# A change to a kernel

A Trainium2 kernel in raw Bass. Each change is traced through the code before it is run; then its result is given, and at the end why.

## The inputs

From the reference program:

~~~python
D_MODEL = 2048
BATCH = 1
SEQ = 256
DEPTH = 1
DEC_BATCH = 8
DEC_SEQ = 8
PAST_LEN = 2048
PAGE_SIZE = 128
SSM_EXPAND = 2
D_INNER = SSM_EXPAND * D_MODEL
SSM_HEAD_DIM = 64
SSM_HEADS = D_INNER // SSM_HEAD_DIM
SSM_GROUPS = 8
SSM_STATE = 128
SSM_CONV = 4
SSM_CHUNK = 128
XBC_DIM = D_INNER + 2 * SSM_GROUPS * SSM_STATE
SC_DIM = D_MODEL
SC_CONV = 3
D_FF = 5632
FFN_CONV = 3
PLE_DIM = 256
EPS = 1e-6
IN_SPLITS = (D_INNER, XBC_DIM, SSM_HEADS, SC_DIM, SC_DIM, SC_DIM, D_MODEL, D_MODEL)
IN_DIM = sum(IN_SPLITS)
kernel_name = "hybrid_ssd_shortconv_convffn_step"
_drawn_inputs = setup_inputs
def setup_inputs(seed: int = 0) -> dict:
    key = jax.random.key(seed)
    ks = iter(jax.random.split(key, 48))
    f32 = jnp.float32
    def nrm(shape, scale=1.0):
        return jax.random.normal(next(ks), shape, f32) * scale
    def gain(shape):
        return 1.0 + nrm(shape, 0.05)
    log_dt = jax.random.uniform(next(ks), (DEPTH, SSM_HEADS), f32,
                                minval=math.log(1e-3), maxval=math.log(1e-1))
    dt0 = jnp.exp(log_dt)
    dt_bias = dt0 + jnp.log(-jnp.expm1(-dt0))
    a_log = jnp.log(jax.random.uniform(next(ks), (DEPTH, SSM_HEADS), f32, minval=1.0, maxval=16.0))
    return {
        'x_prompt': nrm((BATCH, SEQ, D_MODEL)),
        'x_sample': nrm((DEC_BATCH, DEC_SEQ, D_MODEL)),
        'state_ssm': nrm((DEPTH, DEC_BATCH, SSM_HEADS, SSM_HEAD_DIM, SSM_STATE), 0.1),
        'state_ssm_conv': nrm((DEPTH, DEC_BATCH, SSM_CONV - 1, XBC_DIM)),
        'state_short_conv': nrm((DEPTH, DEC_BATCH, SC_CONV - 1, SC_DIM)),
        'state_ffn_conv': nrm((DEPTH, DEC_BATCH, FFN_CONV - 1, D_FF)),
        'p_prompt': nrm((DEPTH, BATCH, SEQ, PLE_DIM)),
        'p_sample': nrm((DEPTH, DEC_BATCH, DEC_SEQ, PLE_DIM)),
        'norm_mix': gain((DEPTH, D_MODEL)),
        'w_in': nrm((DEPTH, D_MODEL, IN_DIM), D_MODEL ** -0.5),
        'ssm_conv_w': nrm((DEPTH, SSM_CONV, XBC_DIM), 0.5),
        'ssm_conv_b': nrm((DEPTH, XBC_DIM), 0.02),
        'ssm_dt_bias': dt_bias,
        'ssm_a_log': a_log,
        'ssm_d': gain((DEPTH, SSM_HEADS)),
        'ssm_norm': gain((DEPTH, D_INNER)),
        'w_ssm_out': nrm((DEPTH, D_INNER, D_MODEL), D_INNER ** -0.5),
        'sc_conv_w': nrm((DEPTH, SC_CONV, SC_DIM), SC_CONV ** -0.5),
        'w_sc_out': nrm((DEPTH, SC_DIM, D_MODEL), SC_DIM ** -0.5),
        'w_o': nrm((DEPTH, D_MODEL, D_MODEL), D_MODEL ** -0.5),
        'norm_ffn': gain((DEPTH, D_MODEL)),
        'w_ffn_gate': nrm((DEPTH, D_MODEL, D_FF), D_MODEL ** -0.5),
        'w_ffn_up': nrm((DEPTH, D_MODEL, D_FF), D_MODEL ** -0.5),
        'ffn_conv_w': nrm((DEPTH, FFN_CONV, D_FF), FFN_CONV ** -0.5),
        'ffn_conv_b': nrm((DEPTH, D_FF), 0.02),
        'w_ffn_down': nrm((DEPTH, D_FF, D_MODEL), D_FF ** -0.5),
        'norm_ple': gain((DEPTH, D_MODEL)),
        'w_ple': nrm((DEPTH, PLE_DIM, D_MODEL), PLE_DIM ** -0.5),
        'w_ple_gate': nrm((DEPTH, D_MODEL, D_MODEL), D_MODEL ** -0.5),
        'norm_final': gain((D_MODEL,)),
    }
def setup_inputs(seed=0):
    import zlib
    import numpy as np
    out = dict(_drawn_inputs(seed))
    spreads = {}
    factors = {'ssm_d': 4.308, 'ffn_conv_b': 6.966, 'norm_ple': 8.0}
    for name, (base, spread) in spreads.items():
        noise = np.random.default_rng([zlib.crc32(name.encode()), seed]).standard_normal(out[name].shape)
        drawn = base * np.exp(spread * noise) if base else spread * noise
        out[name] = __import__('jax').numpy.asarray(drawn.astype(out[name].dtype))
    for name, factor in factors.items():
        out[name] = (out[name] * factor).astype(out[name].dtype)
    return out
~~~

## The kernel

This version passes the check below. Parts that the changes do not touch are left out, as marked.

~~~python
import concourse.bass as bass
from concourse import mybir
from contextlib import ExitStack
F32 = mybir.dt.float32
F32R = mybir.dt.float32r
ALU = mybir.AluOpType
ACT = mybir.ActivationFunctionType
P = 128
DM = 2048
SEQ = 256
NB, LB = 8, 8
NS = NB * LB
NT = SEQ + NS
DI = 4096
HEADS, HD, GROUPS, NST = 64, 64, 8, 128
HPG = HEADS // GROUPS
XBC = DI + 2 * GROUPS * NST
DFF = 5632
PLE = 256
EPS = 1e-6
KM = DM // P
K_X, K_SC, K_F = 4, 3, 3
# ... lines 23 to 30 left out
PW = 1024
RING = 4
AHEAD = 3
def padded(taps):
    first = SEQ + taps - 1
    step = LB + taps - 1
    return first, step, first + NB * step
PARAMS = {}
# ... lines 39 to 42 left out
    PARAMS[_name] = (_n, _rows)
    _n += _rows
N_PARAMS = _n
PARAM_BLOCKS = -(-N_PARAMS // P)
PARAM_SOURCE = {"cx": "ssm_conv_w", "cxb": "ssm_conv_b", "gy": "ssm_norm", "g1": "norm_mix",
                "cs": "sc_conv_w", "g2": "norm_ffn", "cf": "ffn_conv_w", "cfb": "ffn_conv_b",
                "g3": "norm_ple"}
# ... lines 50 to 55 left out
        self.per = sum(pieces_of(s) for s in steps)
# ... lines 57 to 63 left out
        head = x(0, 1, 2) + [("dtab", 0)] + x(3, 4, 5)
    else:
        head = x(0, 1) + [("norm", 0)] + x(2, 3, 4) + OUT8 + x(5)
# ... lines 67 to 90 left out
    Seg("ssm", 0, 0, 1, ssm_steps(True)),
    Seg("ssm", 0, 1, GROUPS, ssm_steps(False), "ssm"),
# ... lines 93 to 110 left out
def hybrid_decoder(nc, ins, outs, scratch):
    ctx = ExitStack()
    with ctx:
        def sem(name):
            return ctx.enter_context(nc.semaphore(name))
        def fixed(name, shape, dt=F32):
            return ctx.enter_context(nc.sbuf_tensor(name, shape, dt))
        def region():
            return ExitStack()
        raw = [fixed(f"raw{s}", [P, PW]) for s in range(RING)]
        whi = [fixed(f"whi{s}", [P, PW], F32R) for s in range(RING)]
        wlo = [fixed(f"wlo{s}", [P, PW], F32R) for s in range(RING)]
        n_hi = fixed("n_hi", [P, KM, NT], F32R)
        n_lo = fixed("n_lo", [P, KM, NT], F32R)
# ... lines 125 to 128 left out
        ident = fixed("ident", [P, P])
        ones = fixed("ones", [P, P])
        tri = fixed("tri", [P, P])
        after = fixed("after", [P, P])
        tri_s = fixed("tri_s", [NS, NS + NB])
        after_s = fixed("after_s", [NS, NS])
        ptab = fixed("ptab", [P, N_PARAMS])
# ... lines 136 to 139 left out
        rstd = fixed("rstd", [P, NT])
# ... lines 141 to 144 left out
        ssm = region()
        def s1(name, shape, dt=F32):
            return ssm.enter_context(nc.sbuf_tensor(name, shape, dt))
        N_KC = 13
        heads_tab = s1("heads_tab", [P, GROUPS, N_KC, HPG])
        hvec = s1("hvec", [HEADS, 3])
        dcol = s1("dcol", [P, HEADS // 2])
        xstate = s1("xstate", [P, NB * (K_X - 1), XBC // P])
        pro = region()
        def s0(name, shape, dt=F32):
            return pro.enter_context(nc.sbuf_tensor(name, shape, dt))
        xrow = s0("xrow", [P, 3, DM])
        xt0 = s0("xt0", [P, KM, NT])
# ... lines 158 to 165 stand in the diff
        zs = s1("zs", [P, 4, NT])
        xpad_mem = s1("xpad", [P, 2 * WX + 10])
        xpad = [xpad_mem[:, i * WX:i * WX + WX + 9] for i in range(2)]
        cv = s1("cv", [P, 2, WX])
# ... lines 170 to 186 left out
        gd = s1("gd", [P, 4])
        ssm.close()
        post = region()
        def s2(name, shape, dt=F32):
            return post.enter_context(nc.sbuf_tensor(name, shape, dt))
        acc_b = s2("acc_b", [P, KM, NT])
        xt = s2("xt", [P, KM, NT])
# ... lines 194 to 203 left out
        nt = s2("nt", [P, 2, 4, NT])
# ... lines 205 to 211 left out
        yrow = [free_b[:, 0:DM], free_b[:, DM:2 * DM], nt[:].rearrange("p a b c -> p (a b c)")[:, 0:DM]]
        gain_rows = s2("gain_rows", [P, DM])
# ... lines 214 to 226 stand in the diff
        WINDOW = NS - SHIFT * (NB - 1)
        N_CONSTS, DVE_LINKS = 8, {"ssm": 34, "sc": 8, "mix": 4, "ffn": 8, "ple": 4}
        flat3 = "p a b -> p (a b)"
        xst, sst = xstate[:].rearrange(flat3), sstate[:].rearrange(flat3)
# ... lines 231 to 237 stand in the diff
        N_PARAM_LOADS = 2 + sum(1 for row, rows in PARAMS.values() for b in range(PARAM_BLOCKS)
                                if max(row, b * P) < min(row + rows, b * P + P))
# ... lines 240 to 242 left out
        raw_loaded = [sem(f"raw_loaded{s}") for s in range(RING)]
        hi_split = sem("hi_split")
        lo_split = sem("lo_split")
# ... lines 246 to 251 left out
        x_loaded = [sem(f"x_loaded{i}") for i in range(4)]
        params_loaded, cols_loaded = sem("params_loaded"), sem("cols_loaded")
        ident_ready, consts_ready, zeroed = sem("ident_ready"), sem("consts_ready"), sem("zeroed")
        x_turned, x_kept_a, x_kept_v = sem("x_turned"), sem("x_kept_a"), sem("x_kept_v")
# ... lines 256 to 261 stand in the diff
        dt_turned, a_kept, dt_sums, dt_decay, heads_ready = (
            sem("dt_turned"), sem("a_kept"), sem("dt_sums"), sem("dt_decay"), sem("heads_ready"))
# ... lines 264 to 292 left out
        def wait(eng, s, value):
            if not isinstance(value, int) or value > 0:
                eng.wait_ge(s, value)
        def first_piece(seg, it):
            return seg.piece0 + (it - seg.start) * seg.per
        def at(i, n=1, size=1):
            return slice(i * size, (i + n) * size) if isinstance(i, int) else bass.ds(i * size, n * size)
# ... lines 300 to 312 left out
        def walk(eng, visit, own=None, links=None):
# ... lines 314 to 373 left out
        def tail_blocks():
            for table, first, rows, _ in TAILS:
                flat = table[:].rearrange("p i k t -> p (i k t)")
# ... lines 377 to 383 left out
        def tail_stores():
            for _, first, rows, name in TAILS:
                n_prompt = rows // (NB + 1)
                for out_name, lo, hi in ((name + "_prompt", 0, n_prompt), (name + "_sample", n_prompt, rows)):
                    dst = outs[out_name][0].rearrange("b k (t f) -> (b k t) f", f=P)
# ... lines 389 to 409 left out
        def _(sp):
            x_rows = ins["x_prompt"][0].rearrange("(c p) d -> p c d", p=P)
            for i in range(4):
                cols = slice(i * DM // 4, (i + 1) * DM // 4)
# ... lines 414 to 429 stand in the diff
                    slot = (seg.piece0 + pos) % RING
                    if pos % 2 == 0:
                        wait(sp, lo_split, base + pos + 1 - RING + 1)
# ... lines 433 to 440 stand in the diff
            sp.wait_ge(tails_stored, 16 * len(list(tail_stores())))
            sp.wait_ge(y_stored, 16 * 3)
        def raw_count(seg, it, pos):
            return 16 * ((seg.piece0 + pos) // RING + 1) + 16 * (seg.per // RING) * (it - seg.start)
# ... lines 445 to 456 left out
                pos += pieces_of(step)
        @block.scalar
# ... lines 459 to 475 stand in the diff
                    wait(act, multiplied, n - RING + 1)
                    activate(whi[slot][:], raw[slot][:], copy).then_inc(hi_split, 1)
            def load_pair(g, q):
                row = (HPG * g + 2 * q) * HD
# ... lines 480 to 506 stand in the diff
                activate(dst, xt[:, 2 * i:2 * i + 2, :], ACT.Square).then_inc(sq_ready, 1)
            def last_squares(it, half):
                i = 2 * it + half
                act.wait_ge(ple_added, 2 * i + 2)
                act.wait_ge(sq_added, ADDED[4] + i)
                activate(sq_pair[half], final[:, 2 * half:2 * half + 2, :], ACT.Square).then_inc(sq_ready, 1)
# ... lines 513 to 516 left out
            def fin(seg, it, j, outs_end):
# ... lines 518 to 521 left out
                activate(c_hi[:, j, :], chunk[:, j, :], copy).then_inc(c_hi_ready, 1)
            def silu_x(g, i):
                act.wait_ge(conv_done, 6 * g + i + 1)
                wait(act, yg_ready, 4 * (g - 1) + (i + 1 if i < 4 else 4))
                dst = xs[:, i, :] if i < 4 else bc[:, i - 4, :]
                activate(dst[:, 0:SEQ], prompt_of(cv[:, i % 2], K_X), ACT.Silu)
                activate(dst[:, SEQ:NT].rearrange("p (b l) -> p b l", l=LB), samples_of(cv[:, i % 2], K_X),
                         ACT.Silu).then_inc(xs_ready, 1)
            def tasks(seg, it, step, pos, outs_end):
# ... lines 531 to 543 stand in the diff
                        act.dma_start(fsrow[:, 0:5, :], ffn_past[0:5 * P].rearrange("(r p) f -> p r f", p=P)
                                      ).then_inc(ftab_loaded, 16)
# ... lines 546 to 550 left out
                    if j == 5:
                        act.wait_ge(pe_kept, 1)
                        activate(peT_hi[:], pef, copy).then_inc(pe_hi, 1)
                    squares(2, j)
                elif kind == "out" and seg.name == "ffnend":
# ... lines 556 to 561 left out
                    if j == 6:
                        act.wait_ge(tail_kept, N_TAIL_BLOCKS)
                        for dst, src in tail_stores():
                            act.dma_start(dst, src).then_inc(tails_stored, 16)
                    if j == 7:
                        with nc.allow_non_contiguous_dma(reason="one row to all partitions"):
                            act.dma_start(gain_rows[:], ins["norm_final"].rearrange("(a n) -> a n", a=1)
                                          .broadcast_to([P, DM])).then_inc(gains_loaded, 16)
                    squares(3, j)
                elif kind == "rms":
                    rms(j)
# ... lines 573 to 579 stand in the diff
                    activate(heads_tab[:, :, 3:5, :].rearrange("p g c h -> p c g h"),
                             ps[:, 5, 0:2 * HEADS].rearrange("p (c g h) -> p c g h", c=2, g=GROUPS), ACT.Exp)
                    activate(heads_tab[0:NS, :, 5, :],
                             ps[0:NS, 5, 2 * HEADS:3 * HEADS].rearrange("p (g h) -> p g h", g=GROUPS), ACT.Exp)
                    activate(heads_tab[:, :, 12, :],
                             ps[:, 6, 0:HEADS].rearrange("p (g h) -> p g h", g=GROUPS), ACT.Exp).then_inc(dt_decay, 1)
                elif kind == "unit" and step[1] == "x":
                    act.wait_ge(multiplied, pw(seg, it, pos + 1))
# ... lines 588 to 594 stand in the diff
                    unit_ps = ps[:, j % 2, :]
                    activate(prompt_of(xpad[j % 2], K_X, K_X - 1), unit_ps[:, 0:SEQ], copy)
                    activate(samples_of(xpad[j % 2], K_X, K_X - 1),
                             unit_ps[:, SEQ:NT].rearrange("p (b l) -> p b l", l=LB), copy).then_inc(xpad_filled, 1)
                    if j:
                        silu_x(g, j - 1)
                elif kind == "unit" and step[1] == "z":
                    if j == 0:
                        silu_x(g, 5)
                        wait(act, vs_done, g)
# ... lines 605 to 610 left out
                elif kind == "ssd2":
                    for quad in range(5):
                        act.wait_ge(q_min, 5 * g + quad + 1)
                        part = wm[:, quad, :] if quad < 4 else wm[0:NS, quad, :]
# ... lines 615 to 692 left out
                elif kind == "end":
# ... lines 694 to 697 left out
                    for c in range(2):
                        act.wait_ge(y_gained, 3 * (KM // 4 - 1))
                        part = yrow[c][:, 0:DM - 512]
                        activate(part, part, copy, scale=rms_t[:, c:c + 1]).then_inc(y_scaled_a, 1)
                    for c in range(3):
# ... lines 703 to 706 left out
                        dst = (outs["y_prompt"][0, c * P:(c + 1) * P, :] if c < 2
# ... lines 708 to 713 left out
        def _(dve):
            own = Own(dve, dve_own)
            v = nc.vector
            tt, ts, stt = v.tensor_tensor, v.tensor_scalar, v.scalar_tensor_tensor
            MUL, ADD, SUB = ALU.mult, ALU.add, ALU.subtract
            def split_lo(seg, it, step, pos):
                for slot, n, p_ in split_steps(seg, it, step, pos):
                    dve.wait_ge(hi_split, n + 1)
                    tt(wlo[slot][:], raw[slot][:], whi[slot][:].bitcast(F32), SUB).then_inc(lo_split, 1)
            def mean_square(n):
                dve.wait_ge(sq_summed, SUMS[n])
# ... lines 725 to 747 stand in the diff
                tt(c_lo[:, j, :], chunk[:, j, :], c_hi[:, j, :].bitcast(F32), SUB).then_inc(c_ready, 1)
            def taps(dst, pad, weights, bias, n):
                own(ts(dst, pad[:, 0:n], weights[0], bias, MUL, ADD) if bias is not None
# ... lines 751 to 768 left out
            def quad_min(g, quad):
# ... lines 770 to 772 left out
                for i in range(n):
                    h = (4 * (quad % 2) if quad < 4 else 0) + i
                    last = ts(wm[0:rows, quad, i * width:(i + 1) * width],
                              ps[0:rows, bank, i * width:(i + 1) * width],
                              hcol[0:rows, 6 + c, h:h + 1], 0.0, SUB, ALU.min)
                last.then_inc(q_min, 1)
            def tasks(seg, it, step, pos, outs_end):
# ... lines 780 to 808 stand in the diff
                    own(ts(w[3], w[2], 2.0, None, ADD))
                    own(v.reciprocal(w[3], w[3]))
                    own(tt(w[3], w[2], w[3], MUL))
# ... lines 812 to 819 left out
                    ts(w[1], w[0], hvec[:, 2:3], -1.0, MUL, MUL).then_inc(dt_done, 1)
# ... lines 821 to 989 left out
                elif kind == "end":
                    dve.wait_ge(sq_summed, SUMS[4])
                    for rows, cols in ((P, slice(0, 2)), (NS, slice(2, 3))):
                        mean = rms_t[0:rows, cols]
# ... lines 994 to 997 left out
                    for c in range(3):
                        rows = P if c < 2 else NS
                        scale = rms_t[0:rows, c:c + 1]
                        if c == 2:
                            dve.wait_ge(y_gained, 3 * (KM // 4 - 1))
                            part = yrow[c][0:rows, 0:DM - 512]
# ... lines 1004 to 1011 left out
        def _(pool):
            g_ = nc.gpsimd
# ... lines 1014 to 1022 left out
            g_.affine_select(out=after[:], in_=after[:], compare_op=ALU.is_gt, fill=0.0, base=0,
                             pattern=[[-1, P]], channel_multiplier=1).then_inc(consts_ready, 1)
            own = Own(pool, pool_own)
# ... lines 1026 to 1033 left out
            own(g_.affine_select(out=last8, in_=last8, compare_op=ALU.is_ge, fill=0.0, base=LB - 1,
                                 pattern=[[LB, NB]], channel_multiplier=-1))
            own(g_.affine_select(out=tri_s[:, 0:NS], in_=tri_s[:, 0:NS], compare_op=ALU.is_ge, fill=0.0, base=0,
# ... lines 1037 to 1042 stand in the diff
                wait(pool, before, tile_n - 1)
                g_.tensor_copy(samples_of(pad, taps, 0, taps - 1),
                               state[:, :, at(t)].rearrange("p (b k) a -> p b (k a)", b=NB)).then_inc(past, 1)
# ... lines 1046 to 1049 left out
            def tasks(seg, it, step):
                kind, j = step[0], step[-1]
                g = it if seg.name == "ssm" else GROUPS
# ... lines 1053 to 1059 stand in the diff
                                g_.memset(xpad[i][:, 0:K_X - 1], 0.0)
                        wait(pool, conv_done, 6 * g)
                        conv_tab = ptab[:, PARAMS["cx"][0]:PARAMS["cx"][0] + (K_X + 1) * (XBC // P)].rearrange(
# ... lines 1063 to 1069 left out
                                  xpast, xtail_kept, j, 6 * g + j, conv_done)
                    if j == 2:
# ... lines 1072 to 1078 stand in the diff
                elif kind == "ssd1":
                    wait(pool, f_ready, 4 * g)
                    gy = PARAMS["gy"][0]
                    g_.tensor_copy(gnrm[:], ptab[:, at(gy + 4 * g, 4)]).then_inc(gnrm_ready, 1)
                elif kind == "pair":
                    pool.wait_ge(ea_exp, 2 * g + j // 2 + 1)
                    pool.wait_ge(h0_loaded[j % 2], 16 * (2 * g + j // 2 + 1))
                    wait(pool, hn_stored[j % 2], 16 * (2 * g + j // 2))
                    for half in range(2):
                        b = slice(4 * half, 4 * half + 4)
                        g_.tensor_tensor(hn[j % 2][:, b, :], h0[j % 2][:, b, :],
                                         ea[:, j, P + NS + 4 * half:P + NS + 4 * half + 4].unsqueeze(2)
                                         .broadcast_to([P, 4, P]), ALU.mult).then_inc(hd_done, 1)
# ... lines 1092 to 1145 left out
        def _(pe):
            mm, turn = nc.tensor.matmul, nc.tensor.transpose
# ... lines 1148 to 1151 left out
            def piece_ready(seg, it, pos):
                wait(pe, lo_split, first_piece(seg, it) + pos + 1)
                return (seg.piece0 + pos) % RING
            def token_rows(c):
                return slice(c * P, c * P + (P if c < 2 else NS))
            def bank_free(seg, it, step):
                kind, j = step[1], step[-1]
                g = it
                early = seg.start == 0 and j < 2
# ... lines 1161 to 1166 stand in the diff
                        wait(pe, z_ready, 4 * g)
                    else:
                        wait(pe, xpad_filled, 6 * g + j - 1)
# ... lines 1170 to 1231 left out
            def rms_sum(n):
# ... lines 1233 to 1235 left out
                last.then_inc(sq_summed, 1)
            def turn_rows(it):
                pe.wait_ge(ple_added, 4 * it)
                for c in range(3):
                    rows = P if c < 2 else NS
# ... lines 1241 to 1253 stand in the diff
                    for n in range(6):
                        rows = P if n < 5 else 64
                        last = turn(ps[:, 2 + n // 4, (n % 4) * P:(n % 4) * P + rows], fsrow[0:rows, n, :],
# ... lines 1257 to 1287 left out
            def tasks(seg, it, step, pos):
                kind, j = step[0], step[-1]
# ... lines 1290 to 1316 stand in the diff
                        pe.wait_ge(out_added, 8 * (seg.chunk0 + it - 1) + j - 1)
                    slot = piece_ready(seg, it, pos)
# ... lines 1319 to 1323 left out
                    for t in range(2):
                        for kk in range(4):
                            cols = slice(kk * 256 + t * P, kk * 256 + t * P + P)
# ... lines 1327 to 1329 left out
                elif kind == "ple":
# ... lines 1331 to 1339 left out
                    for t in range(4):
                        if j % 2 and t == 3:
                            pe.wait_ge(var_ready, 2 + j // 2)
                        for kk in range(2):
                            cols = slice(kk * 512 + t * P, kk * 512 + t * P + P)
                            last = three(ps[:, 4 * (j % 2) + t, 0:NT], whi[slot][:, cols], wlo[slot][:, cols],
                                         peT_hi[:, kk, :], peT_lo[:, kk, :], kk == 0, kk == 1)
                    last.then_inc(multiplied, 1)
# ... lines 1348 to 1353 stand in the diff
                            rows = P if c < 2 else NS
                            last = turn(ps[0:rows, bank, c * HEADS:(c + 1) * HEADS], wm[0:HEADS, i, token_rows(c)],
                                        ident[0:HEADS, 0:HEADS])
# ... lines 1357 to 1365 left out
                    mm(ps[:, 6, 0:HEADS], ones[:], dta(1, P), start=False, stop=True).then_inc(dt_sums, 1)
# ... lines 1367 to 1389 left out
                elif kind == "ssd2":
# ... lines 1391 to 1399 left out
                    for half in range(2):
                        for i in range(2):
                            q = 2 * half + i
                            c0 = i * (P + NS + NB)
                            for h in range(2):
                                dst = ps[h * HD:(h + 1) * HD, 6 + half, :]
# ... lines 1406 to 1491 left out
def kernel(**inputs):
# ... lines 1493 to 1497 left out
    arrays, ins, outs = {}, {}, {}
# ... lines 1499 to 1501 left out
        ins[name] = nc.dram_tensor(f"in_{name}", a.shape, _mybir.dt.from_np(a.dtype), kind="ExternalInput").ap()
    for name, shape in _OUTS:
        outs[name] = nc.dram_tensor(f"out_{name}", shape, F32, kind="ExternalOutput").ap()
    scratch = nc.dram_tensor("residual", (P, KM, NT), F32, kind="Internal").ap()
# ... lines 1506 to 1508 left out
~~~

## The check

Each version is built for the chip and then run in the instruction-level simulator with its race detector on. The run must end, and the outputs must be finite and agree with the reference within bounds. A version can fail by a data race, a semaphore race, a deadlock, NaN or inf, wrong values, a read of memory that it has not written, or a refusal by the build. The simulator fills memory that was never written with NaN and refuses most reads of bytes that still belong to an earlier tile.

## Change 1, to the kernel above

~~~diff
--- before.py
+++ after.py
@@ -158,8 +158,15 @@
         prow = s0("prow", [P, PARAM_BLOCKS, P])
         xsrow = s0("xsrow", [P, 9, P])
         ssrow = s0("ssrow", [P, 2, P])
-        sq0 = s0("sq0", [P, 2, 4, NT])
-        nt0 = s0("nt0", [P, 2, 4, NT])
+        xg = s0("xg", [P, KM, NT])
+        sq_a = s0("sq_a", [P, 512])
+        sq_v = s0("sq_v", [P, 512])
+        ssq = s0("ssq", [P, 3, 4])
+        ms = s0("ms", [P, 3])
+        rcol = s0("rcol", [P, 3])
+        grow = s0("grow", [KM, P])
+        drow = s0("drow", [P, HEADS])
+        g1col = s0("g1col", [P, KM])
         pro.close()
         xs = s1("xs", [P, 4, NT])
         bc = s1("bc", [P, 2, NT])
@@ -214,13 +221,14 @@
         rms_t = s2("rms_t", [P, 3])
         post.close()
         ps = ctx.enter_context(nc.psum_tensor("ps", [P, 8, 512], F32))
-        RMS_BANK, VS_BANK, DT_BANK = (None, 3, 7, 7, 7), 2, 7
+        RMS_BANK, VS_BANK, DT_BANK = (None, 6, 7, 7, 7), 2, 7
+        X_BANKS = 6
         final = chunk
         sq_pair = [sig_b[:], cmul[:]]
-        SQUARES = (None, 0, 4, 12, 20)
+        SQUARES = (None, 0, 0, 8, 16)
         ADDED = (None, 0, 0, 7, 14)
         OUTS_BEFORE = (None, 0, 8 * C_F, 8 * (C_F + N_F))
-        SUMS = (None, 4, 5, 6, 7)
+        SUMS = (None, 0, 1, 2, 3)
         QUADS = ((0, 7), (0, 2), (1, 3), (1, 4), (2, 5))
         HN_BANKS = (7, 2)
         SHIFT = 3
@@ -231,7 +239,7 @@
         TAB_COPIES = [(ptab[:, 0:512], 512), (ptab[:, 512:N_PARAMS], N_PARAMS - 512),
                       (xst[:, 0:512], 512), (xst[:, 512:1024], 512), (xst[:, 1024:1152], 128),
                       (sst[:, 0:256], 256)]
-        TAB_BANKS = (0, 1, 2, 4, 5, 6)
+        TAB_BANKS = (2, 3, 4, 5, 6, 1)
         TAB_SOURCES = [[(prow[:, b, :], P) for b in range(4)], [(prow[0:N_PARAMS - 512, 4, :], N_PARAMS - 512)],
                        [(xsrow[:, b, :], P) for b in range(4)], [(xsrow[:, b, :], P) for b in range(4, 8)],
                        [(xsrow[:, 8, :], P)], [(ssrow[:, b, :], P) for b in range(2)]]
@@ -256,6 +264,9 @@
         tab_turned, tab_kept = sem("tab_turned"), sem("tab_kept")
         x_saved, x_back = sem("x_saved"), sem("x_back")
         sq_ready, sq_added = sem("sq_ready"), sem("sq_added")
+        g1_loaded, g1_turned, g1_kept = sem("g1_loaded"), sem("g1_turned"), sem("g1_kept")
+        xsq_a, xsq_v, rstd_spread = sem("xsq_a"), sem("xsq_v"), sem("rstd_spread")
+        xg_a, xg_v = sem("xg_a"), sem("xg_v")
         sq_summed, var_ready, ysum_ready = sem("sq_summed"), sem("var_ready"), sem("ysum_ready")
         rstd_ready, n_full, n_hi_ready, n_ready = sem("rstd_ready"), sem("n_full"), sem("n_hi_ready"), sem("n_ready")
         dt_min, dt_exp, a_exp, dt_done = sem("dt_min"), sem("dt_exp"), sem("a_exp"), sem("dt_done")
@@ -414,16 +425,6 @@
                 sp.dma_start(xrow[:, 0:2, cols], x_rows[:, :, cols]).then_inc(x_loaded[i], 16)
                 sp.dma_start(xrow[0:NS, 2, cols], ins["x_sample"].rearrange("b l d -> (b l) d")[:, cols]
                              ).then_inc(x_loaded[i], 16)
-            for block_i in range(PARAM_BLOCKS):
-                for name, (row, rows) in PARAMS.items():
-                    lo, hi = max(row, block_i * P), min(row + rows, block_i * P + P)
-                    if lo < hi:
-                        src = ins[PARAM_SOURCE[name]]
-                        src = src if len(src.shape) == 1 else src[0]
-                        flat = src.rearrange("k n -> (k n)") if len(src.shape) == 2 else src
-                        sp.dma_start(prow[lo - block_i * P:hi - block_i * P, block_i, :],
-                                      flat[(lo - row) * P:(hi - row) * P].rearrange("(r f) -> r f", f=P)
-                                      ).then_inc(params_loaded, 16)
             def visit(seg, it):
                 base = first_piece(seg, it)
                 for pos, block_of_w, width in pieces(seg, it):
@@ -433,8 +434,13 @@
                         sp.sem_inc(loads_let_go, 1)
                     sp.dma_start(raw[slot][:].rearrange("p (k n) -> p k n", n=width),
                                  block_of_w).then_inc(raw_loaded[slot], 16)
+                    if seg.name == "ssm" and seg.start == 0 and pos == 0:
+                        sp.dma_start(xsrow[:], ins["state_ssm_conv"][0].rearrange("b k (t f) -> (b k t) f", f=P)
+                                     .rearrange("(r p) f -> p r f", p=P)).then_inc(params_loaded, 16)
+                        sp.dma_start(ssrow[:], ins["state_short_conv"][0].rearrange("b k (t f) -> (b k t) f", f=P)
+                                     .rearrange("(r p) f -> p r f", p=P)).then_inc(params_loaded, 16)
             walk(sp, visit)
-            sp.wait_ge(x_saved, 16)
+            sp.wait_ge(x_saved, 16 * 4)
             sp.wait_ge(hfin_stored, 16 * GROUPS)
             for i in range(2):
                 sp.wait_ge(hn_stored[i], 16 * GROUPS * 2)
@@ -459,17 +465,17 @@
         def _(act):
             own = Own(act, act_own)
             copy, activate = ACT.Copy, nc.scalar.activation
-            act.dma_start(xsrow[:], ins["state_ssm_conv"][0].rearrange("b k (t f) -> (b k t) f", f=P)
-                          .rearrange("(r p) f -> p r f", p=P)).then_inc(params_loaded, 16)
-            act.dma_start(ssrow[:], ins["state_short_conv"][0].rearrange("b k (t f) -> (b k t) f", f=P)
-                          .rearrange("(r p) f -> p r f", p=P)).then_inc(params_loaded, 16)
-            with nc.allow_non_contiguous_dma(reason="a few columns of one value per head"):
-                act.dma_start(hvec[:, 0:1], ins["ssm_dt_bias"][0].rearrange("(h a) -> h a", a=1)).then_inc(cols_loaded, 16)
-                act.dma_start(hvec[:, 1:2], ins["ssm_a_log"][0].rearrange("(h a) -> h a", a=1)).then_inc(cols_loaded, 16)
-                for half in range(2):
-                    d_half = ins["ssm_d"].rearrange("a (q two) -> two a q", two=2)[half]
-                    act.dma_start(dcol[half * HD:half * HD + HD, :],
-                                  d_half.broadcast_to([HD, HEADS // 2])).then_inc(cols_loaded, 16)
+            act.dma_start(grow[:], ins["norm_mix"][0].rearrange("(r f) -> r f", f=P)).then_inc(g1_loaded, 16)
+            for block_i in range(PARAM_BLOCKS):
+                for name, (row, rows) in PARAMS.items():
+                    lo, hi = max(row, block_i * P), min(row + rows, block_i * P + P)
+                    if lo < hi:
+                        src = ins[PARAM_SOURCE[name]]
+                        src = src if len(src.shape) == 1 else src[0]
+                        flat = src.rearrange("k n -> (k n)") if len(src.shape) == 2 else src
+                        act.dma_start(prow[lo - block_i * P:hi - block_i * P, block_i, :],
+                                      flat[(lo - row) * P:(hi - row) * P].rearrange("(r f) -> r f", f=P)
+                                      ).then_inc(params_loaded, 16)
             def split_hi(seg, it, step, pos):
                 for slot, n, p_ in split_steps(seg, it, step, pos):
                     wait(act, raw_loaded[slot], raw_count(seg, it, p_))
@@ -480,27 +486,47 @@
                 act.dma_start(h0[q % 2][:], ins["state_ssm"][0].rearrange("b h p n -> (h p) b n")[at(row, P)]
                               ).then_inc(h0_loaded[q % 2], 16)
             def rms(n):
-                if n == 1:
-                    for h in range(4):
-                        wait(act, x_kept_v, 2 * h + 2)
-                        wait(act, x_kept_a, 2 * h + 2)
-                        wait(act, sq_summed, h - 1)
-                        activate(sq0[:, h % 2], xt0[:, 4 * h:4 * h + 4, :], ACT.Square).then_inc(sq_ready, 1)
-                    for i in range(AHEAD):
-                        act.wait_ge(raw_loaded[i], 16)
-                        activate(whi[i][:], raw[i][:], copy).then_inc(hi_split, 1)
                 act.wait_ge(var_ready, n)
                 activate(rstd[:], var[:], ACT.Sqrt).then_inc(rstd_ready, 1)
                 if n in (2, 3):
                     keep_ple(2 * n - 3)
                 for h in range(4):
                     act.wait_ge(n_full, 4 * (n - 1) + h + 1)
-                    activate(n_hi[:, 4 * h:4 * h + 4, :], (nt0 if n == 1 else nt)[:, h % 2], copy
-                             ).then_inc(n_hi_ready, 1)
+                    activate(n_hi[:, 4 * h:4 * h + 4, :], nt[:, h % 2], copy).then_inc(n_hi_ready, 1)
+            def first_split(i):
+                act.wait_ge(raw_loaded[i], 16)
+                activate(whi[i][:], raw[i][:], copy).then_inc(hi_split, 1)
+            def start():
+                act.wait_ge(consts_ready, 1)
+                activate(rcol[:, 0:1], ones[:, 0:1], ACT.Sqrt)
+                for i in range(4):
+                    act.wait_ge(x_loaded[i], 32)
+                    wait(act, xsq_a, i)
+                    activate(sq_a[:], xrow[:, 1, i * 512:(i + 1) * 512], ACT.Square,
+                             accum_out=ssq[:, 1, i:i + 1]).then_inc(xsq_a, 1)
+                    if i == 0:
+                        act.wait_ge(g1_kept, 1)
+                    if i == 3:
+                        act.wait_ge(var_ready, 1)
+                        activate(rcol[:, 0:2], ms[:, 0:2], ACT.Sqrt)
+                        activate(rcol[0:NS, 2:3], ms[0:NS, 2:3], ACT.Sqrt).then_inc(rstd_ready, 1)
+                    for k in (4 * i, 4 * i + 2):
+                        act.wait_ge(x_turned, k + 1)
+                        activate(xt0[:, k, :], ps[:, k % X_BANKS, 0:NT], copy).then_inc(x_kept_a, 1)
+                    for k in (4 * i + 1, 4 * i + 3):
+                        act.wait_ge(x_kept_v, k // 2 + 1)
+                        activate(xg[:, k, :], xt0[:, k, :], copy, scale=g1col[:, k:k + 1]).then_inc(xg_a, 1)
+                first_split(0)
+                first_split(1)
+                for h in range(4):
+                    act.wait_ge(n_full, h + 1)
+                    activate(n_hi[:, 4 * h:4 * h + 4, :], xg[:, 4 * h:4 * h + 4, :], copy).then_inc(n_hi_ready, 1)
+                    if h == 0:
+                        first_split(2)
             def squares(n, i):
                 act.wait_ge(out_added, OUTS_BEFORE[n] - 8 + i + 1)
                 if i == 0:
-                    act.wait_ge(sq_summed, SUMS[n - 1])
+                    wait(act, sq_summed, SUMS[n - 1])
                 if i >= 3:
                     act.wait_ge(sq_added, ADDED[n] + i - 2)
                 dst = sq_sum[:] if i == 0 else sq_pair[i % 2]
@@ -531,13 +557,7 @@
                 kind, j = step[0], step[-1]
                 g = it if seg.name == "ssm" else GROUPS
                 if kind == "start":
-                    for k in range(0, KM, 2):
-                        act.wait_ge(x_turned, k + 1)
-                        activate(xt0[:, k, :], ps[:, k % 8, 0:NT], copy).then_inc(x_kept_a, 1)
-                    act.wait_ge(x_kept_v, 8)
-                    act.wait_ge(x_kept_a, 8)
-                    act.dma_start(scratch, xt0[:]).then_inc(x_saved, 16)
-                    rms(1)
+                    start()
                 elif kind == "out" and seg.name == "mixend":
                     if j == 0:
                         act.wait_ge(f_ready, 4 * C_F)
@@ -573,7 +593,7 @@
                 elif kind == "unit" and step[1] == "dt":
                     act.wait_ge(dt_min, 1)
                     activate(wm[0:HEADS, 2, 0:NT], wm[0:HEADS, 1, 0:NT], ACT.Exp).then_inc(dt_exp, 1)
-                    act.wait_ge(cols_loaded, 16 * 4)
+                    act.wait_ge(cols_loaded, 16 * 3)
                     activate(hvec[:, 2:3], hvec[:, 1:2], ACT.Exp).then_inc(a_exp, 1)
                 elif kind == "dtab":
                     act.wait_ge(dt_sums, 1)
@@ -588,7 +608,8 @@
                     wait(act, conv_done, 6 * g + j - 1)
                     wait(act, xtail_kept, 6 * g + j - 1)
                     if seg.start == 0 and j == 0:
-                        act.wait_ge(x_saved, 16)
+                        act.wait_ge(x_saved, 16 * 4)
+                        act.wait_ge(tab_kept, len(TAB_COPIES))
                     if j == 0:
                         load_pair(g, 0)
                         load_pair(g, 1)
@@ -725,23 +746,74 @@
                 own(ts(var[:], ps[:, RMS_BANK[n], 0:NT], 1.0 / DM, EPS, MUL, ADD))
                 v.reciprocal(var[:], var[:]).then_inc(var_ready, 1)
             def rms(n):
-                src, full = (xt0, nt0) if n == 1 else (xt, nt)
                 gain = PARAMS[f"g{n}"][0]
                 dve.wait_ge(rstd_ready, n)
                 def gained(h):
                     wait(dve, n_ready, 4 * (n - 1) + h - 1)
                     for q in range(4):
                         k = 4 * h + q
-                        last = stt(full[:, h % 2, q, :], src[:, k, :], ptab[:, gain + k:gain + k + 1], rstd[:], MUL, MUL)
+                        last = stt(nt[:, h % 2, q, :], xt[:, k, :], ptab[:, gain + k:gain + k + 1], rstd[:], MUL, MUL)
                     last.then_inc(n_full, 1)
                 def lower(h):
                     dve.wait_ge(n_hi_ready, 4 * (n - 1) + h + 1)
-                    tt(n_lo[:, 4 * h:4 * h + 4, :], full[:, h % 2], n_hi[:, 4 * h:4 * h + 4, :].bitcast(F32),
+                    tt(n_lo[:, 4 * h:4 * h + 4, :], nt[:, h % 2], n_hi[:, 4 * h:4 * h + 4, :].bitcast(F32),
                        SUB).then_inc(n_ready, 1)
                 for h in range(4):
                     gained(h)
                     if h:
                         lower(h - 1)
+                lower(3)
+            def start():
+                dve.wait_ge(g1_turned, 1)
+                v.tensor_copy(g1col[:], ps[:, 7, 0:KM]).then_inc(g1_kept, 1)
+                for i in range(4):
+                    cols = slice(i * 512, (i + 1) * 512)
+                    dve.wait_ge(x_loaded[i], 32)
+                    for n, (c, rows) in enumerate(((0, P), (2, NS))):
+                        part = xrow[0:rows, c, cols]
+                        wait(dve, xsq_v, 2 * i + n)
+                        stt(sq_v[0:rows], part, 1.0, part, MUL, MUL, accum_out=ssq[0:rows, c, i:i + 1]).then_inc(xsq_v, 1)
+                    if i == 3:
+                        dve.wait_ge(xsq_a, 4)
+                        dve.wait_ge(xsq_v, 8)
+                        for rows, of in ((P, slice(0, 2)), (NS, slice(2, 3))):
+                            mean = ms[0:rows, of]
+                            own(v.reduce_sum(mean, ssq[0:rows, of, :], axis=mybir.AxisListType.X))
+                            own(ts(mean, mean, 1.0 / DM, EPS, MUL, ADD))
+                            last = v.reciprocal(mean, mean)
+                        last.then_inc(var_ready, 1)
+                    for k in (4 * i + 1, 4 * i + 3):
+                        dve.wait_ge(x_turned, k + 1)
+                        v.tensor_copy(xt0[:, k, :], ps[:, k % X_BANKS, 0:NT]).then_inc(x_kept_v, 1)
+                    if i == 0:
+                        dve.wait_ge(g1_kept, 1)
+                    for k in (4 * i, 4 * i + 2):
+                        dve.wait_ge(x_kept_a, k // 2 + 1)
+                        ts(xg[:, k, :], xt0[:, k, :], g1col[:, k:k + 1], None, MUL).then_inc(xg_v, 1)
+                def first_split(n):
+                    dve.wait_ge(hi_split, n + 1)
+                    tt(wlo[n][:], raw[n][:], whi[n][:].bitcast(F32), SUB).then_inc(lo_split, 1)
+                def scaled(h):
+                    part = xg[:, 4 * h:4 * h + 4, :]
+                    dve.wait_ge(xg_a, 2 * h + 2)
+                    dve.wait_ge(xg_v, 2 * h + 2)
+                    tt(part, part, ps[:, RMS_BANK[1], 0:NT].unsqueeze(1).broadcast_to([P, 4, NT]), MUL
+                       ).then_inc(n_full, 1)
+                def lower(h):
+                    dve.wait_ge(n_hi_ready, h + 1)
+                    tt(n_lo[:, 4 * h:4 * h + 4, :], xg[:, 4 * h:4 * h + 4, :],
+                       n_hi[:, 4 * h:4 * h + 4, :].bitcast(F32), SUB).then_inc(n_ready, 1)
+                first_split(0)
+                first_split(1)
+                dve.wait_ge(rstd_spread, 1)
+                scaled(0)
+                scaled(1)
+                lower(0)
+                scaled(2)
+                lower(1)
+                first_split(2)
+                scaled(3)
+                lower(2)
                 lower(3)
             def fin(seg, it, j):
                 dve.wait_ge(c_hi_ready, 4 * (seg.chunk0 + it) + j + 1)
@@ -780,29 +852,23 @@
                 kind, j = step[0], step[-1]
                 g = it if seg.name == "ssm" else GROUPS
                 if kind == "start":
-                    for k in range(1, KM, 2):
-                        dve.wait_ge(x_turned, k + 1)
-                        v.tensor_copy(xt0[:, k, :], ps[:, k % 8, 0:NT]).then_inc(x_kept_v, 1)
-                    for n, (dst, rows_of) in enumerate(TAB_COPIES):
-                        dve.wait_ge(tab_turned, n + 1)
-                        v.tensor_copy(dst, ps[:, TAB_BANKS[n], 0:rows_of]).then_inc(tab_kept, 1)
-                    dve.wait_ge(tab_kept, len(TAB_COPIES))
-                    dve.wait_ge(x_kept_v, KM // 2)
-                    dve.wait_ge(x_kept_a, KM // 2)
-                    mean_square(1)
-                    for n in range(AHEAD):
-                        dve.wait_ge(hi_split, n + 1)
-                        tt(wlo[n][:], raw[n][:], whi[n][:].bitcast(F32), SUB).then_inc(lo_split, 1)
-                    rms(1)
+                    start()
                 elif kind == "rsum":
                     mean_square(j)
                 elif kind == "rms":
                     rms(j)
                 elif kind == "unit" and step[1] == "dt":
+                    dve.wait_ge(cols_loaded, 16 * 3)
+                    for half in range(2):
+                        v.tensor_copy(dcol[half * HD:half * HD + HD, :],
+                                      drow[half * HD:half * HD + HD, :].rearrange("p (q two) -> p two q", two=2)[:, half, :])
+                    for n, (dst, rows_of) in enumerate(TAB_COPIES):
+                        dve.wait_ge(tab_turned, n + 1)
+                        v.tensor_copy(dst, ps[:, TAB_BANKS[n], 0:rows_of]).then_inc(tab_kept, 1)
                     w = [wm[0:HEADS, i, 0:NT] for i in range(5)]
                     dve.wait_ge(multiplied, pw(seg, it, pos + 1))
-                    dve.wait_ge(cols_loaded, 16 * 4)
-                    dve.wait_ge(x_saved, 16)
+                    dve.wait_ge(cols_loaded, 16 * 3)
+                    dve.wait_ge(x_saved, 16 * 4)
                     own(ts(w[0], ps[0:HEADS, DT_BANK, 0:NT], hvec[:, 0:1], None, ADD))
                     stt(w[1], w[0], -1.0, w[0], MUL, ALU.min).then_inc(dt_min, 1)
                     dve.wait_ge(dt_exp, 1)
@@ -1037,6 +1103,14 @@
                                  pattern=[[1, NS]], channel_multiplier=-1))
             g_.affine_select(out=after_s[:], in_=after_s[:], compare_op=ALU.is_gt, fill=0.0, base=0,
                              pattern=[[-1, NS]], channel_multiplier=1).then_inc(consts_ready, 1)
+            with nc.allow_non_contiguous_dma(reason="one value per head"):
+                pool.dma_start(hvec[:, 0:1], ins["ssm_dt_bias"][0].rearrange("(h a) -> h a", a=1)).then_inc(cols_loaded, 16)
+                pool.dma_start(hvec[:, 1:2], ins["ssm_a_log"][0].rearrange("(h a) -> h a", a=1)).then_inc(cols_loaded, 16)
+            pool.dma_start(drow[:], ins["ssm_d"].broadcast_to([P, HEADS])).then_inc(cols_loaded, 16)
+            for i in range(4):
+                pool.wait_ge(x_kept_v, 2 * i + 2)
+                pool.wait_ge(x_kept_a, 2 * i + 2)
+                pool.dma_start(scratch[:, 4 * i:4 * i + 4, :], xt0[:, 4 * i:4 * i + 4, :]).then_inc(x_saved, 16)
             g_.memset(heads_tab[:], 0.0).then_inc(zeroed, 1)
             g_.memset(acc_a[:], 0.0).then_inc(zeroed, 1)
             def past_and_last(pad, taps, state, tail, t, filled, past, kept, j, tile_n, before):
@@ -1053,7 +1127,7 @@
                 if kind == "unit" and step[1] == "x":
                     if j == 0:
                         if seg.start == 0:
-                            pool.wait_ge(x_saved, 16)
+                            pool.wait_ge(x_saved, 16 * 4)
                             pool.wait_ge(n_ready, 4)
                             pool.wait_ge(tab_kept, len(TAB_COPIES))
                             for i in range(2):
@@ -1072,7 +1146,7 @@
                         wait(pool, yg_ready, 4 * g)
                         if seg.start == 0:
                             pool.wait_ge(heads_ready, 1)
-                            pool.wait_ge(cols_loaded, 16 * 4)
+                            pool.wait_ge(cols_loaded, 16 * 3)
                         g_.tensor_copy(gd[:], dcol[:, at(4 * g, 4)])
                         g_.tensor_copy(hcol[:].rearrange("p a b -> p (a b)"),
                                        heads_tab[:, at(g)].rearrange("p a k h -> p (a k h)")).then_inc(hcol_ready, 1)
@@ -1161,6 +1235,8 @@
                 if kind == "dt":
                     return DT_BANK
                 if kind == "x":
+                    if early and j:
+                        pe.wait_ge(tab_kept, len(TAB_COPIES))
                     if j == 0:
                         wait(pe, z_ready, 4 * g - 1)
                     elif j == 1:
@@ -1241,13 +1317,6 @@
                     for m in range(4):
                         last = turn(ps[0:rows, 4 + c, m * P:(m + 1) * P], final[:, m, token_rows(c)], ident[:])
                     last.then_inc(y_turned, 1)
-            def rms_first():
-                for h in range(4):
-                    pe.wait_ge(sq_ready, h + 1)
-                    for q in range(4):
-                        last = mm(ps[:, RMS_BANK[1], 0:NT], ones[:], sq0[:, h % 2, q, :],
-                                  start=h + q == 0, stop=h + q == 6)
-                    last.then_inc(sq_summed, 1)
             def turn_inputs(j):
                 if j == 3:
                     pe.wait_ge(ftab_loaded, 32)
@@ -1290,27 +1359,36 @@
                 g = it if seg.name == "ssm" else GROUPS
                 if kind == "start":
                     pe.wait_ge(ident_ready, 2)
+                    pe.wait_ge(g1_loaded, 16)
+                    turn(ps[:, 7, 0:KM], grow[:], ident[0:KM, 0:KM]).then_inc(g1_turned, 1)
                     for k in range(KM):
                         if k % 4 == 0:
                             pe.wait_ge(x_loaded[k // 4], 32)
-                        if k >= 8:
-                            pe.wait_ge(x_kept_v if k % 2 else x_kept_a, (k - 8) // 2 + 1)
+                        if k >= X_BANKS:
+                            pe.wait_ge(x_kept_v if k % 2 else x_kept_a, (k - X_BANKS) // 2 + 1)
                         for c in range(3):
                             rows = P if c < 2 else NS
-                            last = turn(ps[:, k % 8, c * P:c * P + rows], xrow[0:rows, c, k * P:(k + 1) * P],
+                            last = turn(ps[:, k % X_BANKS, c * P:c * P + rows], xrow[0:rows, c, k * P:(k + 1) * P],
                                         ident[0:rows, 0:rows])
                         last.then_inc(x_turned, 1)
-                    pe.wait_ge(consts_ready, N_CONSTS)
-                    pe.wait_ge(params_loaded, 16 * N_PARAM_LOADS)
-                    pe.wait_ge(x_kept_v, KM // 2)
-                    pe.wait_ge(x_kept_a, KM // 2)
-                    for n, sources in enumerate(TAB_SOURCES):
-                        for m, (src, rows) in enumerate(sources):
-                            last = turn(ps[:, TAB_BANKS[n], m * P:m * P + rows], src, ident[0:rows, 0:rows])
-                        last.then_inc(tab_turned, 1)
-                    rms_first()
+                    pe.wait_ge(rstd_ready, 1)
+                    for c in range(3):
+                        rows = P if c < 2 else NS
+                        last = mm(ps[:, RMS_BANK[1], token_rows(c)], rcol[0:rows, c:c + 1].broadcast_to([rows, P]),
+                                  ident[0:rows, 0:rows], start=True, stop=True)
+                    last.then_inc(rstd_spread, 1)
                 elif kind == "unit":
+                    if step[1] == "dt":
+                        pe.wait_ge(g1_kept, 1)
                     unit(seg, it, step, pos)
+                    if step[1] == "dt":
+                        pe.wait_ge(params_loaded, 16 * N_PARAM_LOADS)
+                        pe.wait_ge(x_kept_v, KM // 2)
+                        pe.wait_ge(x_kept_a, KM // 2)
+                        for n, sources in enumerate(TAB_SOURCES):
+                            for m, (src, rows) in enumerate(sources):
+                                last = turn(ps[:, TAB_BANKS[n], m * P:m * P + rows], src, ident[0:rows, 0:rows])
+                            last.then_inc(tab_turned, 1)
                 elif kind == "out":
                     pe.wait_ge(c_ready, 4 * (seg.chunk0 + it))
                     if j >= 2:
@@ -1348,6 +1426,7 @@
                 elif kind == "rsum":
                     rms_sum(j)
                 elif kind == "dtab":
+                    pe.wait_ge(consts_ready, N_CONSTS)
                     pe.wait_ge(dt_done, 1)
                     for bank, i in ((2, 0), (3, 1)):
                         for c in range(3):
~~~

### Trace

1. The diff, in order.
- Region `pro`: `sq0`, `nt0` leave; `xg`, `sq_a`, `sq_v`, `ssq`, `ms`, `rcol`, `grow`, `drow`, `g1col` enter.
- Constants: `RMS_BANK[1]` 3→6, `X_BANKS = 6`, `SQUARES`, `SUMS`, `TAB_BANKS`.
- Eight new semaphores.
- SP: parameter loads leave; `xsrow`/`ssrow` loads follow the first weight piece of the first `ssm` segment; `x_saved` target is 64.
- ACT: parameter and `grow` loads at the head; `start()` replaces the first norm; new targets in dt and x.
- DVE: `start()`; `TAB_COPIES` move to the dt unit, which also gets a new `dcol` copy.
- Pool: `hvec`, `drow` and residual DMAs, new wait targets.
- PE: gain transpose, six x banks, `rstd_spread`, table turns after dt, `consts_ready` wait moved to dtab.

2. Space. `sq0` and `nt0` held 2·2·4·320·4 = 20480 bytes, the size of `xg` alone. The rest adds 2048+2048+48+12+12+512+256+64 = 5000 bytes to `pro`. Regions `ssm` and `post` overlay it and are partly left out, so the total cannot be formed. The printed `post` tensors alone (`acc_b`, `xt`, `nt`, `gain_rows`) hold about 59 KB. No printed line shows `pro` to be the peak.

3. Gain column. PE waits `g1_loaded` 16 and turns `grow` [16,128] into bank 7, columns 0:16. DVE copies to `g1col` and raises `g1_kept`. ACT waits `g1_kept` before its first `scale=g1col[:, k:k + 1]`, and DVE waits it before its first `ts`. Bank 7 is also `DT_BANK`; PE waits `g1_kept` before the dt unit. Closed.

4. Can the x loop lock or collide? PE for k=6 waits `x_kept_a` 1 (k=0), for k=7 `x_kept_v` 1 (k=1), for k=15 `x_kept_v` 5 (k=9). Six is even, so each bank keeps its reader. ACT trip 0 copies k=0,2, then waits `x_kept_v` 1 and 2 for k=1,3. DVE copies k=1,3 first, then waits `x_kept_a` 1 and 2. Both copy before they wait on the other. In trip 3 ACT squares before it waits `var_ready`; DVE waits `xsq_a` 4, so that square feeds the wait. PE needs only trip 2's copies for k=15. No cycle.

5. Statistics. ACT fills `ssq[:,1,0:4]`, DVE fills `ssq[:,0,0:4]` and `ssq[0:64,2,0:4]`, eight `xsq_v`. The reduction reads rows 0:128 of columns 0:2 and rows 0:64 of column 2, so no unwritten bytes. `own` separates reduce, scale and reciprocal. The square roots write `rcol[:,0:2]` and `rcol[0:64,2:3]`. PE reads only `rcol[0:rows, c:c+1]`. The dummy square root reads `ones` behind `consts_ready` 1; the line naming the first increment is left out, though its value is overwritten. Whether the accumulator of `scalar_tensor_tensor` adds, the Trainium skill does not say; a sum is the form intended.

6. Spread. `lhsT` is `rcol` broadcast to [rows,128], `rhs` is `ident`, so every output partition gets `rcol[n]` in column n. Three single groups with `start=True` use columns 0:128, 128:256, 256:320 of bank 6. The Trainium skill's page "PSUM — Partial Sum Buffer" says a starting matmul clears bits, not data, over the bank; nothing accumulates, so earlier columns stand. DVE waits `rstd_spread` before reading.

7. Scaling and splits. `scaled(h)` waits `xg_a` and `xg_v` at 2h+2: 2 at h=0, 8 at h=3, the totals produced. ACT does splits 0 and 1, then n_hi[0], then split 2; DVE asks for hi_split 3 after `lower(1)`, which needs n_hi[1], so it has been issued. n_full, n_hi_ready and n_ready each reach 4, which the later `4 * (n - 1)` offsets expect. `hi_split` and `lo_split` gain 3, as `AHEAD`.

8. Shifted counts. `sq_ready` loses 4 and `SQUARES` falls from 4,12,20 to 0,8,16. `sq_summed` loses its four and `SUMS` becomes 1,2,3. `var_ready` and `rstd_ready` still get one each for the first norm. Consistent.

9. Do table turns overwrite live banks? Banks 1 to 5 held x transposes; PE waits both `x_kept` at 8. Bank 6 held the spread, last read by `scaled(3)`. The dt unit contracts all 16 k blocks of n_hi/n_lo, the last from `lower(3)`, behind `scaled(3)` on DVE; its n_ready wait is in left-out lines, and without it the moving operand would itself be unready. Bank 1 is met again by x with j=1, where `if early and j: pe.wait_ge(tab_kept, len(TAB_COPIES))` holds PE. Banks 2 to 6 return in dtab behind `dt_done`, which DVE raises after its copies.

10. Does that late table work lock? PE x1 and ACT x0 wait `tab_kept` 6, which DVE raises in dt from `tab_turned`, raised by PE after its dt unit. Were x before dt in the step list, this would be a cycle; the list is left out. The printed `x(0, 1, 2) + [("dtab", 0)]` leaves dt to be placed ahead. `params_loaded` totals all loads, two now from SP after a first `ssm` piece that waits on no slot. It is met only at the total, so two queues sharing it do no harm.

11. Overlay. `prow`, `xsrow`, `ssrow` and `drow` now outlive `start`, while s1 tensors share those bytes. DVE's first `wm` writes follow its drow copies, all six `tab_turned` waits and `x_saved` 64. ACT waits `tab_kept` before `load_pair` and `xpad`; its dt write follows `dt_min`. Pool waits `tab_kept` before its memset. xrow readers are covered by x_turned, xsq_a and xsq_v.

12. `dcol`. `drow` view gives d[2q+half] on partitions half·64 onward, as before. Pool reads dcol after its earlier `tab_kept` wait; DVE writes dcol before those copies, and the Trainium skill's TensorE page gives VectorE a strict FIFO. `cols_loaded` has three DMAs and every printed wait says 48.

13. Residual. Pool's four stores wait `x_kept_v` and `x_kept_a` at 2i+2, matching 4i..4i+3, and raise 64, which all printed waiters ask. These delay the `heads_tab` memset. ACT's heads_tab writes follow `conv_done`, behind Pool's `past` for x0, which comes after the memset in Pool order; explicit `zeroed` waits are left out.

14. `drow` is loaded outside the allow block, unlike `gain_rows`; its last dimension is contiguous, where the old strided half was not. A small doubt remains about a build check.

15. Weighed: no printed line yields a certain fault. The riskiest new access is the table turn into bank 6 and the late reads of `prow`/`xsrow` under s1 tensors, closed by the dt data dependence and `act.wait_ge(tab_kept, len(TAB_COPIES))`. The remaining doubts are dt's place in the step list, the first `consts_ready` increment and the space total. The forecast is a pass.

Verdict before the run: it passes the check (chance of passing: 73 in 100).

### Result

The version passed the check. It also gave the right result on a Trainium2 chip.

## Why change 1 passed

A near version failed with a data race:

~~~text
PsumBankConflict: PSUM bank conflict (core 0): Activation READ(ps) and the earlier DVE READ(ps) both use PSUM bank 0, partitions 0-31, and nothing orders them: the earlier instruction is DVE instruction #4 and engine Activation is only synchronized with DVE instructions through #1.
Prior Instruction I-3295 : DVE TensorCopy wait:S[x_turned]>=1 out=[dt.float32@xt0_set:[[5120, 128], [1, 320]]] in=[dt.float32@ps_set:[[4096, 128], [1, 320]]]  update:S[x_kept_v]++1
[cut]
~~~

From that version to this one (the hunks that bear on the fault; 8 others are left out):

~~~diff
--- before.py
+++ after.py
@@ -509,7 +511,10 @@
                         activate(rcol[:, 0:2], ms[:, 0:2], ACT.Sqrt)
                         activate(rcol[0:NS, 2:3], ms[0:NS, 2:3], ACT.Sqrt).then_inc(rstd_ready, 1)
-                    for k in range(4 * i, 4 * i + 4):
+                    for k in (4 * i, 4 * i + 2):
                         act.wait_ge(x_turned, k + 1)
-                        activate(xg[:, k, :], ps[:, k % X_BANKS, 0:NT], copy, scale=g1col[:, k:k + 1]).then_inc(x_kept_a, 1)
+                        activate(xt0[:, k, :], ps[:, k % X_BANKS, 0:NT], copy).then_inc(x_kept_a, 1)
+                    for k in (4 * i + 1, 4 * i + 3):
+                        act.wait_ge(x_kept_v, k // 2 + 1)
+                        activate(xg[:, k, :], xt0[:, k, :], copy, scale=g1col[:, k:k + 1]).then_inc(xg_a, 1)
                 first_split(0)
                 first_split(1)
@@ -778,7 +783,12 @@
                             last = v.reciprocal(mean, mean)
                         last.then_inc(var_ready, 1)
-                    for k in range(4 * i, 4 * i + 4):
+                    for k in (4 * i + 1, 4 * i + 3):
                         dve.wait_ge(x_turned, k + 1)
                         v.tensor_copy(xt0[:, k, :], ps[:, k % X_BANKS, 0:NT]).then_inc(x_kept_v, 1)
+                    if i == 0:
+                        dve.wait_ge(g1_kept, 1)
+                    for k in (4 * i, 4 * i + 2):
+                        dve.wait_ge(x_kept_a, k // 2 + 1)
+                        ts(xg[:, k, :], xt0[:, k, :], g1col[:, k:k + 1], None, MUL).then_inc(xg_v, 1)
                 def first_split(n):
                     dve.wait_ge(hi_split, n + 1)
@@ -786,4 +796,6 @@
                 def scaled(h):
                     part = xg[:, 4 * h:4 * h + 4, :]
+                    dve.wait_ge(xg_a, 2 * h + 2)
+                    dve.wait_ge(xg_v, 2 * h + 2)
                     tt(part, part, ps[:, RMS_BANK[1], 0:NT].unsqueeze(1).broadcast_to([P, 4, NT]), MUL
                        ).then_inc(n_full, 1)
@@ -1352,6 +1366,5 @@
                             pe.wait_ge(x_loaded[k // 4], 32)
                         if k >= X_BANKS:
-                            pe.wait_ge(x_kept_v, k - X_BANKS + 1)
-                            pe.wait_ge(x_kept_a, k - X_BANKS + 1)
+                            pe.wait_ge(x_kept_v if k % 2 else x_kept_a, (k - X_BANKS) // 2 + 1)
                         for c in range(3):
                             rows = P if c < 2 else NS
~~~

The place most easily broken was the first norm's transposed x in PSUM: each block is wanted twice, raw in `xt0` and times the gain in `xg`. In the near version both ACT and DVE ran `for k in range(4 * i, 4 * i + 4)` and each read `ps[:, k % X_BANKS, 0:NT]` behind `x_turned` alone. The message names that pair on bank 0: an Activation read and the earlier DVE `TensorCopy` into `xt0`, "and nothing orders them". Two reads suffice; the Trainium skill's PSUM page says reads against reads on one bank and quadrant collide.

Here each bank has one reader. ACT copies `for k in (4 * i, 4 * i + 2)`, DVE copies `for k in (4 * i + 1, 4 * i + 3)`, and the gained copy reads SBUF, `xt0[:, k, :]`, behind `act.wait_ge(x_kept_v, k // 2 + 1)` or `dve.wait_ge(x_kept_a, k // 2 + 1)`. Since `X_BANKS = 6` is even, a bank keeps its parity, and PE's wait `x_kept_v if k % 2 else x_kept_a` names that bank's last reader. `scaled` then waits `xg_a` and `xg_v`, because two engines fill `xg`.

The rule comes from the message and that page.

The trace in hindsight. Step 4 decided it: "Six is even, so each bank keeps its reader", and both engines copy before waiting on the other; its counts 1, 1 and 5 recount correctly. It did not name the collision of two reads.

Step 13's "explicit `zeroed` waits are left out" is a guess: no printed line shows that such waits exist. Step 15 called the table turns riskiest, while the near version broke in the x loop.

Steps 2, 5, 9 and 10 rested partly on left-out lines or a guess: the space total, the first `consts_ready` increment, the accumulator's sum, dt's n_ready wait and dt's place before x. The pass settles space, the build check of step 14, dt's place and the sum.

To carry over. When a change makes two engines take the same PSUM data, check that each bank has one reader at a time, since two unordered reads on one bank and quadrant collide, and that the writer's reuse wait covers that reader.
